# A change to a kernel

A Trainium2 kernel in raw Bass. Each change is traced through the code before it is run; then its result is given, and at the end why.

## The inputs

From the reference program:

~~~python
D_MODEL = 1024
BATCH = 1
SEQ = 256
DEPTH = 2
HEAD_DIM = 64
ROPE_DIM = HEAD_DIM // 4
ROPE_THETA = 500000.0
NORM_EPS = 1e-6
NEG_INF = -1e30
FORCE_SCORE = 1e6
NSA_HEADS = 8
NSA_KV_GROUPS = 2
NSA_HPG = NSA_HEADS // NSA_KV_GROUPS
CMP_LEN = 32
CMP_STRIDE = 16
SLC_BLOCK = 64
SLC_TOPK = 16
WINDOW = 512
FOX_HEADS = 8
Q_BLOCK = 128
SLC_SUB = 32
NSA_Q = NSA_HEADS * HEAD_DIM
NSA_KV = NSA_KV_GROUPS * HEAD_DIM
NSA_GATES = 3 * NSA_HEADS
FOX_W = FOX_HEADS * HEAD_DIM
A_SPLITS = (NSA_Q, NSA_KV, NSA_KV, NSA_KV, NSA_KV, NSA_KV, NSA_KV, NSA_GATES, FOX_W, FOX_W, FOX_W, FOX_HEADS)
IN_A_WIDTH = sum(A_SPLITS)
MIX_A_WIDTH = NSA_Q + FOX_W
GLA_HEADS = 4
GLA_DK = D_MODEL // 2
GLA_DV = D_MODEL
GLA_DK_HEAD = GLA_DK // GLA_HEADS
GLA_DV_HEAD = GLA_DV // GLA_HEADS
GLA_RANK = 16
GLA_TAU = 16.0
GLA_CHUNK = 64
C_SPLITS = (GLA_DK, GLA_DK, GLA_DV, GLA_DV, GLA_RANK)
IN_C_WIDTH = sum(C_SPLITS)
D_FF = ((8 * D_MODEL // 3 + 127) // 128) * 128
N_EXPERTS = 8
TOP_K = 2
~~~

The reference program's inputs, by name, type and shape:

~~~text
x: float32 [1, 256, 1024]
a_norm: float32 [1, 1024]
a_w_in: float32 [1, 1024, 2848]
a_q_norm: float32 [1, 64]
a_k_norm: float32 [1, 64]
a_pe_k: float32 [1, 32, 64]
a_pe_v: float32 [1, 32, 64]
a_cmp_k_w1: float32 [1, 2048, 64]
a_cmp_k_w2: float32 [1, 64, 64]
a_cmp_v_w1: float32 [1, 2048, 64]
a_cmp_v_w2: float32 [1, 64, 64]
a_gate_bias: float32 [1, 24]
a_fox_q_norm: float32 [1, 64]
a_fox_k_norm: float32 [1, 64]
a_fox_f_bias: float32 [1, 8]
a_w_out: float32 [1, 1024, 1024]
f_norm: float32 [1, 1024]
f_w_gate: float32 [1, 1024, 2816]
f_w_up: float32 [1, 1024, 2816]
f_w_down: float32 [1, 2816, 1024]
c_norm: float32 [1, 1024]
c_w_in: float32 [1, 1024, 3088]
c_w_a2: float32 [1, 16, 512]
c_b_a: float32 [1, 512]
c_o_norm: float32 [1, 256]
c_w_out: float32 [1, 1024, 1024]
m_norm: float32 [1, 1024]
m_router: float32 [1, 1024, 8]
m_w_gate: float32 [1, 8, 1024, 2816]
m_w_up: float32 [1, 8, 1024, 2816]
m_w_down: float32 [1, 8, 2816, 1024]
~~~

## The kernel

This version passes the check below. Parts that the changes do not touch are left out, as marked.

~~~python
from contextlib import ExitStack
import concourse.bass as bass
import numpy as np
from concourse import mybir
F32 = mybir.dt.float32
F32R = mybir.dt.float32r
BF16 = mybir.dt.bfloat16
I32 = mybir.dt.int32
U32 = mybir.dt.uint32
ALU = mybir.AluOpType
ACT = mybir.ActivationFunctionType
AX = mybir.AxisListType
P = 128
SEQ, DM = 256, 1024
NT = SEQ // P
NK = DM // P
HD = 64
# ... lines 18 to 25 left out
BLK = 512
# ... lines 27 to 29 left out
NE = 8
CAP = 128
TURN, GATHER = 4, 6
# ... lines 33 to 35 left out
GH = 4
# ... lines 37 to 45 left out
U_MOE = U_C_OUT + 2 * NK // UB
EXP_UNITS = NCH * CHUNK_UNITS
# ... lines 48 to 52 left out
C_ID, C_TRI, C_ONES, C_IOTA, C_LEV = 0, 128, 256, 384, 512
# ... lines 54 to 64 left out
R_NORM = 290
# ... lines 66 to 69 left out
R_END = R_PE + 2 * 16
# ... lines 71 to 115 left out
def trunk(nc, x_d, w_d, const_d, mask_d, small_d, comp_d, wa2_d, row_d, out_d):
    ctx = ExitStack()
    with ctx:
        def sb(name, shape, dt=F32):
            return ctx.enter_context(nc.sbuf_tensor(name, shape, dt))
# ... lines 121 to 126 left out
        hn = sb("hn", [P, NT, DM])
        hT_hi = sb("hT_hi", [P, NK, SEQ], F32R)
        hT_lo = sb("hT_lo", [P, NK, SEQ], F32R)
# ... lines 130 to 133 left out
        sml = sb("sml", [P, R_END])
        wa2 = sb("wa2", [32, 512])
        ss = sb("ss", [P, NT])
        rstd = sb("rstd", [P, NT])
        mhalf = sb("mhalf", [P, 32])
        esc = sb("esc", [P, 2, 512])
# ... lines 140 to 158 left out
        ident = cst[:, C_ID:C_ID + P]
        tri = cst[:, C_TRI:C_TRI + P]
        ones = cst[:, C_ONES:C_ONES + P]
        iota = cst[:, C_IOTA:C_IOTA + P]
        mident = msk[:, 1024:1024 + P]
        bank = [ctx.enter_context(nc.psum_tensor(f"bank{i}", [P, 512], F32)) for i in range(8)]
# ... lines 165 to 167 left out
        proj = [proj4[:, i, :, :] for i in (5, 0, 2, 3, 4, 1)]
# ... lines 169 to 230 left out
        arena_ctx.close()
        sg = sb("sg", [P, 2, CH])
# ... lines 233 to 252 stand in the diff
            assert tab_at[0] + n <= 600
            tab_at[0] += n
# ... lines 255 to 263 left out
        picked = cf(16).rearrange("p (t n) -> p t n", t=2)
        cur = cf(4).rearrange("p (w t) -> p w t", w=2)
        over = cf(2 * NE).rearrange("p (w n) -> p w n", w=2)
# ... lines 267 to 273 left out
        slot_token = cf(NE).bitcast(I32)
        token_id = cst[:, C_TOK:C_TOK + NT].bitcast(I32)
# ... lines 276 to 288 stand in the diff
        def turned_before(g):
            return sum(NT * NK if j in GAINED else NT * 2 for j in range(g))
        def gain_col(g, k):
            return R_ON + k % 2 if g == 4 else R_NORM + NK * GAINED[g] + k
        def turned_at(g, t, k):
            return turned_before(g) + (t * NK + k + 1 if g in GAINED else t * 2 + k // 4 + 1)
# ... lines 295 to 321 left out
        def _(sp):
# ... lines 323 to 328 left out
            sp.dma_start(sml[:, :], small_d[:, :]).then_inc(S["gain_in"], 16)
# ... lines 330 to 355 left out
            sp.wait_ge(S["route"], 1)
# ... lines 357 to 371 left out
        def _(pool):
            chain = [0]
            def link(ins):
                chain[0] += 1
                ins.then_inc(S["pool_chain"], 1)
                pool.wait_ge(S["pool_chain"], chain[0])
# ... lines 378 to 382 left out
            def norm(n):
                pool.wait_ge(S["ss"], NT * (n + 1))
                inv_root(rstd[:], ss[:], DM, NT, "rstd")
# ... lines 386 to 392 left out
            norm(1)
            norm(2)
# ... lines 395 to 403 stand in the diff
            nc.gpsimd.dma_start(table_d.rearrange("(p n) o -> p (n o)", p=P), tab_zero).then_inc(S["tables_zero"], 16)
            nc.gpsimd.dma_start(sums_d[Y_NONE:Y_NONE + 1, :], zero_row).then_inc(S["tables_zero"], 16)
# ... lines 406 to 410 left out
                                                 bass.IndirectOffsetOnAxis(table_at[:, 2 * w + t:2 * w + t + 1], 0),
                                                 token_id[:, t:t + 1], None).then_inc(S["table_out"], 16)
# ... lines 413 to 421 stand in the diff
                pool.wait_ge(S["xg_psum"], 2 * (n - 1))
                nc.gpsimd.indirect_dma_start(hn[:, n % 2, :], None, tokens_d[:, :],
# ... lines 424 to 434 left out
            for i in range(4):
                nc.gpsimd.indirect_dma_start(picks[:, i, :], None, sums_d[:, :],
# ... lines 437 to 439 left out
        def _(pe):
            mm = nc.tensor.matmul
# ... lines 442 to 456 left out
            def keep_busy(n, b):
                for _ in range(n):
                    mm(bank[b][:, :], mident, msk[:, 0:512], start=True, stop=True)
# ... lines 460 to 500 left out
            def in_group(cg):
                if cg >= 2:
                    pe.wait_ge(S["proj"], 2 * (cg - 1))
# ... lines 504 to 511 left out
            pe.wait_ge(S["proj"], 2)
            for v in range(2):
# ... lines 514 to 517 left out
                last.then_inc(S["kc_psum"], 1)
# ... lines 519 to 521 left out
            pe.wait_ge(S["blk"], 4)
# ... lines 523 to 787 left out
            pe.wait_ge(S["zb"], GH)
# ... lines 789 to 803 left out
            by_tile(U_C_IN, 5, (2, 3), None, (1, 4),
                    lambda: transposes(gm, 4, 0, lambda half: pe.wait_ge(S["mixed"], 2 * (half + 1))))
            by_tile(U_C_OUT, 0, C_OUT_BANKS[0], 4, (0, 4),
                    lambda: transposes(gm, 4, 1, lambda half: pe.wait_ge(S["mixed"], GH + 2 * (half + 1))))
# ... lines 808 to 810 left out
            keep_busy(3, 5)
            small_products(5, sw_router, bank[4][0:16, 0:SEQ]).then_inc(S["logitsT_psum"], 1)
            keep_busy(3, 5)
            pe.wait_ge(S["logitsT"], 1)
            for t in range(NT):
                last = mm(bank[4][:, SEQ + t * 8:SEQ + t * 8 + 8], hact[0:16, 0, t * P:(t + 1) * P],
                          cst[0:16, C_FOLD:C_FOLD + NE], start=True, stop=True)
            last.then_inc(S["logits"], 1)
            keep_busy(12, 5)
# ... lines 820 to 846 stand in the diff
                    if i < 2:
                        pe.wait_ge(S["ysb"], kth * 2 + half + 1)
                    mm(bank[DRAIN_BANKS[i]][:, :], combT[:, t, :], y_hi[:, half * BLK:(half + 1) * BLK],
                       start=True, stop=False)
                    mm(bank[DRAIN_BANKS[i]][:, :], combT[:, t, :], y_lo[:, half * BLK:(half + 1) * BLK],
                       start=False, stop=True).then_inc(S["scat"], 1)
            def expert(e, base, par, fresh=False, drain=False, second=False):
# ... lines 854 to 857 left out
                def m_gate_up(c, half):
                    w = split_unit(pos_g(c, half, fresh))
                    tokens = slice(par * P, (par + 1) * P)
                    for k in range(4 * half, 4 * half + 4):
                        last = mm3(bank[(par + c) % 2][:, :], hT_hi[:, k, tokens], hT_lo[:, k, tokens], *w(k % 4),
                                   k == 0, k == NK - 1)
                    last.then_inc(S["units_used"], 1)
                def m_hidden_T(c):
                    pe.wait_ge(S["m_hact"], e * NCH + (c + 1))
                    if c or not fresh:
                        pe.wait_ge(S["m_h2T"], e * NCH + c)
                    for j in range(2):
                        last = nc.tensor.transpose(bank[2][:, j * P:(j + 1) * P],
                                                   hact[:, (par + c) % 2, j * P:(j + 1) * P], ident)
                    last.then_inc(S["m_h2T_psum"], 1)
                def m_down(c):
                    w = split_unit(pos_d(c, drain))
                    pe.wait_ge(S["m_h2T"], e * NCH + (c + 1))
# ... lines 876 to 878 left out
                    for j in range(2):
                        for half in range(2):
                            last = mm3(bank[4 + half][:, :], h2_hi[:, (par + c) % 2, j * P:(j + 1) * P],
                                       h2_lo[:, (par + c) % 2, j * P:(j + 1) * P], *w(2 * j + half),
# ... lines 883 to 906 stand in the diff
                        half = c - GATHER - 1
                        pe.wait_ge(S[("rows_even", "rows_odd")[(e + 1) % 2]], 16 * ((e + 2) // 2))
                        turn_rows(half, (e + 1) % 2, (3, 7)[half])
                    if c >= 2 or not fresh:
                        m_down(c - 2)
                if drain:
                    m_hidden_T(NCH - 1)
                    m_down(NCH - 2)
                    m_down(NCH - 1)
# ... lines 916 to 926 stand in the diff
            with pe.Fori(NE, NE + OVER_ROUNDS) as e:
                with pe.If(n_over > e - NE):
                    expert(e, U_END, 0, fresh=True, drain=True, second=True)
        @block.scalar
        def _(act):
            A = nc.scalar.activation
            def norm(n, t):
# ... lines 934 to 939 left out
                A(hn[:, t, :], x[:, t, :], ACT.Square, accum_out=ss[:, t:t + 1]).then_inc(S["ss"], 1)
            def split(u):
# ... lines 942 to 944 left out
                nc.scalar.copy(whi[:, u % SPLIT, :, :], raw[:, u % RAW, :, :]).then_inc(S["w_hi"], 1)
            def turned(g, t):
                cols = slice(t * P, (t + 1) * P)
                for half in range(2):
                    src = bank[TURN_BANKS[g][t][half]]
                    act.wait_ge(S["hT_psum"], 4 * g + 2 * t + half + 1)
                    if g not in GAINED:
                        nc.scalar.copy(hT_hi[:, half * 4:half * 4 + 4, cols],
                                       src[:, :].rearrange("p (k n) -> p k n", k=4)).then_inc(S["hT_hi"], 1)
                        continue
                    for j in range(4):
                        k = half * 4 + j
                        gc = gain_col(g, k)
                        A(hT_hi[:, k, cols], src[:, j * P:(j + 1) * P], ACT.Copy, scale=sml[:, gc:gc + 1])\
                          .then_inc(S["hT_hi"], 1)
# ... lines 960 to 968 left out
            for parts, src in small_weights:
                nc.scalar.copy(parts[:, :, 0, :], src).then_inc(S["sw_hi"], 1)
            act.wait_ge(S["rstd"], 1)
            for cg in range(A_IN_CG):
# ... lines 973 to 975 left out
                for t in range(NT):
                    A(proj[cg][:, t, 0:w], bank[4 + 2 * (cg % 2) + t][:, 0:w], ACT.Copy, scale=rstd[:, t:t + 1])\
                      .then_inc(S["proj"], 1)
                if cg < A_IN_CG - 1:
                    split(2 * cg + 5)
                if cg == 2:
                    act.wait_ge(S["hid_in"], 1)
                    A(gel[0:HD, 1, 0:60], gel[0:HD, 2, 0:60], ACT.Tanh, scale=0.7978845608028654).then_inc(S["tanh"], 1)
                    act.wait_ge(S["gate_z"], 1)
                    A(gat, gat, ACT.Exp, scale=-1.0).then_inc(S["gate_e"], 1)
                    act.wait_ge(S["fox_z"], 1)
                    A(fz[:, 2, :], fz[:, 1, :], ACT.Exp, scale=-1.0).then_inc(S["act_chain"], 1)
                    act.wait_ge(S["act_chain"], 1)
                    A(fz[:, 3, :], fz[:, 2, :], ACT.Ln, bias=1.0).then_inc(S["fox_l"], 1)
# ... lines 990 to 995 left out
            A(sc, sc, ACT.Exp, scale=HD ** -0.5).then_inc(S["cmp_e"], 1)
# ... lines 997 to 1002 left out
            for u in range(AU):
# ... lines 1004 to 1008 left out
                for j in range(n):
                    last = A(pbuf[:, u % 2, j * kw:(j + 1) * kw], bank[SCORE_BANKS[u % 3]][:, j * kw:(j + 1) * kw], ACT.Exp,
                             scale=HD ** -0.5, bias=negm[:, seq_of(u), h0 + j:h0 + j + 1],
# ... lines 1012 to 1023 left out
            act.wait_ge(S["rstd"], 2)
            n_steps = len(steps)
            for i, (c, t) in enumerate(steps):
# ... lines 1027 to 1032 left out
                A(sg[:, i % 2, :], bank[i % 2][:, 0:CH], ACT.Silu, scale=rstd[:, t:t + 1]).then_inc(S["silu"], 1)
                if t and c < NCH - 1:
                    split(freed + 3)
                if i >= 1:
                    act.wait_ge(S["h2T_psum"], i)
                    nc.scalar.copy(h2_hi[:, (i - 1) % 2, :], bank[2][:, 0:CH]).then_inc(S["h2_hi"], 1)
# ... lines 1039 to 1042 left out
            nc.scalar.copy(h2_hi[:, (n_steps - 1) % 2, :], bank[2][:, 0:CH]).then_inc(S["h2_hi"], 1)
# ... lines 1044 to 1050 left out
            nc.scalar.copy(roots, bank[7][:, 0:SEQ]).then_inc(S["roots"], 1)
            split(U_C_IN + 3)
            act.wait_ge(S["z"], 1)
            for h in range(GH):
                A(gz.rearrange("p (t h n) -> p t h n", t=NT, h=GH)[:, :, h, :],
                  bank[4 + h // 2][:, h % 2 * SEQ:(h % 2 + 1) * SEQ].rearrange("p (t n) -> p t n", t=NT),
                  ACT.Identity, bias=sml[:, R_BA + h:R_BA + h + 1]).then_inc(S["zb"], 1)
            act.wait_ge(S["zb"], GH)
            A(ge, gz, ACT.Abs).then_inc(S["absz"], 1)
            act.wait_ge(S["absz"], 1)
            A(ge, ge, ACT.Exp, scale=-1.0).then_inc(S["act_chain"], 1)
            act.wait_ge(S["act_chain"], 2)
            A(ge, ge, ACT.Ln, bias=1.0).then_inc(S["soft"], 1)
            split(U_C_IN + 4)
            act.wait_ge(S["logd"], 1)
            A(ga, gz, ACT.Exp, scale=1.0 / 16.0).then_inc(S["decay"], 1)
            split(U_C_IN + 5)
            split(U_C_IN + 6)
            def vr(cg, only=None):
                half = cg % 2
                for t in range(NT) if only is None else (only,):
# ... lines 1072 to 1077 left out
                    A(dst, b[:, :], ACT.Copy if cg < 4 else ACT.Silu, scale=rstd[:, t:t + 1]).then_inc(S["gla_vr"], 1)
            def level_copy(l):
# ... lines 1080 to 1085 left out
                nc.scalar.copy(block_of(level_k(l), l - 1, 1), block_of(level_k(l - 1), l - 1, 1))                  .then_inc(S["lev_copy"], 1)
            def far_copy():
# ... lines 1088 to 1091 left out
                nc.scalar.copy(block_of(kfar, NLEV - 1, 1), block_of(level_k(NLEV - 1)[:, 0:512], NLEV - 1, 1))                  .then_inc(S["lev_copy"], 1)
# ... lines 1093 to 1117 left out
            nc.scalar.copy(far, bank[LEVEL_BANKS[NLEV]][:, :]).then_inc(S["far_sb"], 1)
# ... lines 1119 to 1128 left out
            split(U_MOE)
            turned(5, 0)
            norm(3, 0)
# ... lines 1132 to 1154 stand in the diff
                act.wait_ge(S["units_used"], U_MOE + (e + 1) * EXP_UNITS)
                if e:
                    act.wait_ge(S["y_stored"], 16 * e)
                for half in range(2):
                    nc.scalar.copy(ybuf[:, half * BLK:(half + 1) * BLK], bank[4 + half][:, :]).then_inc(S["y_out"], 1)
            def final_sums(e, used):
                act.wait_ge(S["units_used"], used)
                for half in range(2):
                    A(y_hi[:, half * BLK:(half + 1) * BLK], bank[4 + half][:, :], ACT.Copy, scale=gslot[:, 0:1])\
                      .then_inc(S["y_hi"], 1)
            def expert(e, base, par, loads, fresh=False, drain=False, second=False):
                def split_unit(pos):
# ... lines 1167 to 1171 left out
                                e * EXP_UNITS + (U_MOE + (max(pos - SPLIT + 1, 0) if second else pos - SPLIT + 1)))
                    nc.scalar.copy(whi[:, u % SPLIT, :, :], raw[:, u % RAW, :, :]).then_inc(S["w_hi"], 1)
                def hidden_turned(c):
# ... lines 1175 to 1183 stand in the diff
                    if c == 2 and not fresh:
                        store_sums(e - 1)
                    split_unit(pos_g(c, 0, fresh) + SPLIT)
                    act.wait_ge(S["units_used"], e * EXP_UNITS + (U_MOE + pos_g(c, 1, fresh) + 1))
                    A(sg[:, (par + c) % 2, :], bank[(par + c) % 2][:, 0:CH], ACT.Silu).then_inc(S["m_silu"], 1)
# ... lines 1189 to 1191 left out
                    if drain and c == TURN:
                        act.wait_ge(S["combT_psum"], e - NE + 2)
                        nc.scalar.copy(gslot[:, :], bank[6][:, 2 * P:2 * P + 1])
# ... lines 1195 to 1209 stand in the diff
            act.wait_ge(S["route"], 1)
            n_over = act.value_load(ovi[0:1, 0:1], min_val=0, max_val=OVER_ROUNDS)
            with act.Fori(NE, NE + OVER_ROUNDS) as e:
# ... lines 1213 to 1215 left out
        def _(dve):
            V = nc.vector
            chain = [0]
            def link(ins):
                chain[0] += 1
                ins.then_inc(S["dve_chain"], 1)
                dve.wait_ge(S["dve_chain"], chain[0])
            def bc(ap, axis, n):
                a = ap.unsqueeze(axis)
                shape = list(a.shape)
                shape[axis] = n
                return a.to_broadcast(shape)
            def split(u):
                dve.wait_ge(S["w_hi"], u + 1)
                V.tensor_tensor(wlo[:, u % SPLIT, :, :], raw[:, u % RAW, :, :], whi[:, u % SPLIT, :, :].bitcast(F32),
                                ALU.subtract).then_inc(S["w_lo"], 1)
            def turned(g, t):
                cols = slice(t * P, (t + 1) * P)
                for half in range(2):
                    src = bank[TURN_BANKS[g][t][half]]
                    if g not in GAINED:
                        at = (slice(None), slice(half * 4, half * 4 + 4), cols)
                        dve.wait_ge(S["hT_hi"], turned_at(g, t, half * 4))
                        V.tensor_tensor(hT_lo[at], src[:, :].rearrange("p (k n) -> p k n", k=4),
                                        hT_hi[at].bitcast(F32), ALU.subtract).then_inc(S["hT"], 1)
                        continue
                    dve.wait_ge(S["hT_hi"], turned_at(g, t, half * 4 + 3))
                    for j in range(4):
                        k = half * 4 + j
                        gc = gain_col(g, k)
# ... lines 1246 to 1288 left out
            for v in range(2):
                dve.wait_ge(S["kc_psum"], v + 1)
                src = bank[v][0:HD, :].rearrange("p (g n) -> p g n", g=NG)
                V.tensor_copy(kc2[0:HD, v, :, :], src).then_inc(S["kc"], 1)
                V.tensor_copy(kc2[HD:P, v, :, 0:SEQ - 1], src[:, :, 1:SEQ]).then_inc(S["kc"], 1)
            dve.wait_ge(S["kc"], 4)
            for v in range(2):
                for g in range(NG):
# ... lines 1297 to 1299 left out
                    V.tensor_tensor(blkT[:, v, 8:16, g, :], first[:, :, 1:NCMP + 1], bc(pe_[:, 8:16], 2, NCMP),
                                    ALU.add).then_inc(S["blk"], 1)
# ... lines 1302 to 1309 left out
            dve.wait_ge(S["proj"], 4)
            V.tensor_tensor(gat.rearrange("p (t n) -> p t n", t=NT), proj[1][:, :, 256:280],
                            bc(sml[:, R_GB:R_GB + 24], 1, NT), ALU.add).then_inc(S["gate_z"], 1)
# ... lines 1313 to 1324 left out
            V.tensor_tensor(uu, uu, xh, ALU.mult).then_inc(S["hid_in"], 1)
# ... lines 1326 to 1332 left out
            V.tensor_tensor(gel[0:HD, 3, 0:60], gel[0:HD, 1, 0:60], xh, ALU.mult).then_inc(S["gelu"], 1)
# ... lines 1334 to 1501 left out
            dve.wait_ge(S["zb"], GH)
            V.scalar_tensor_tensor(gz, gz, 0.0, ge, ALU.min, ALU.subtract).then_inc(S["logd"], 1)
# ... lines 1504 to 1506 left out
            def level_up(l):
# ... lines 1508 to 1516 left out
                if l == NLEV:
# ... lines 1518 to 1521 left out
                    V.tensor_tensor(block_of(kfar, l - 1, 0), block_of(level_k(l - 1)[:, 0:512], l - 1, 0),
                                    last[:, 0:GH, 1:2].to_broadcast([P, GH, 64]), ALU.mult).then_inc(S["lev"], 1)
# ... lines 1524 to 1531 left out
                V.tensor_tensor(total(l), pairs[:, :, 0], pairs[:, :, 1], ALU.mult).then_inc(S["dve_chain"], 1)
                chain[0] += 1
            def take_same():
                for t in range(NT):
                    dve.wait_ge(S["lev_psum"], t + 1)
                    V.tensor_tensor(att[:, t, :].rearrange("p (h n) -> p h n", h=GH),
                                    bank[4 + t][:, :].rearrange("p (h n) -> p h n", h=GH), bc(ident, 1, GH), ALU.mult)                     .then_inc(S["lev_taken"], 1)
            def take(l):
# ... lines 1540 to 1548 left out
                V.copy_predicated(dst, bc(mask, 1, NT * GH), src).then_inc(S["lev_taken"], 1)
            def mixed(t, heads_):
                dve.wait_ge(S["gla_rstd"], t + 1)
                for h in heads_:
# ... lines 1553 to 1555 left out
                    V.scalar_tensor_tensor(gm[:, t, h * 256:(h + 1) * 256], b[:, i % 2 * 256:(i % 2 + 1) * 256],
                                           ors[:, i:i + 1], gr[:, t, h * 256:(h + 1) * 256], ALU.mult, ALU.mult)                     .then_inc(S["mixed"], 1)
# ... lines 1558 to 1580 left out
            mixed(0, (0, 1))
            mixed(0, (2, 3))
            turned(4, 0)
            mixed(1, (0, 1))
            split(U_C_IN + 13)
            mixed(1, (2, 3))
# ... lines 1587 to 1592 left out
            residual(U_C_OUT, 1, 0, C_OUT_BANKS, 6)
            turned(5, 0)
            residual(U_C_OUT, 1, 1, C_OUT_BANKS, 6)
# ... lines 1596 to 1608 stand in the diff
                                     ALU.mult))
            for t in range(NT):
                link(V.max(mx[:, t, :], lg[:, t, :]))
                link(V.max_index(mxi[:, t, :], mx[:, t, :], lg[:, t, :]))
            link(V.tensor_copy(idf, mxi[:, :, :]))
            V.tensor_tensor(ee, mx[:, :, 1], mx[:, :, 0], ALU.subtract).then_inc(S["gap"], 1)
# ... lines 1615 to 1618 left out
            V.tensor_tensor(picked, oh[:, 0, :, :], oh[:, 1, :, :], ALU.add).then_inc(S["picked"], 1)
            def gates():
                dve.wait_ge(S["gap_exp"], 1)
                link(V.tensor_scalar(w12[:, :, 0], ee, 1.0, None, ALU.add))
                link(V.reciprocal(w12[:, :, 0], w12[:, :, 0]))
                link(V.tensor_tensor(w12[:, :, 1], w12[:, :, 0], ee, ALU.mult))
                link(V.memset(gate[:, :, :], 0.0))
                for t in range(NT):
# ... lines 1627 to 1640 stand in the diff
                link(V.tensor_tensor(osel, osel, bc(over[:, 0, :], 1, R), ALU.mult))
                for col in (slot, gate):
                    link(V.tensor_tensor(ovt, bc(col[:, :, 0:NE], 2, R), bc(osel, 1, NT), ALU.mult))
                    link(V.tensor_reduce(col[:, :, NE:NE + R], ovt, AX.X, ALU.add))
                link(V.tensor_scalar(slot[:, :, NE:NE + R], slot[:, :, NE:NE + R], -float(CAP), None, ALU.add))
                link(V.tensor_tensor(osel, osel, bc(iota[:, 0:NE], 1, R), ALU.mult))
                link(V.tensor_reduce(ovf[:, 1:1 + R], osel, AX.X, ALU.add))
                V.tensor_copy(ovi[:, :], ovf[0:1, :]).then_inc(S["route"], 1)
            def prepare(col, k, before_gates=None):
                V.tensor_copy(cur[:, 0, :].unsqueeze(2), slot[:, :, bass.ds(col, 1)]).then_inc(S["cur"], 1)
                dve.wait_ge(S["cur"], k * 2 + 1)
                V.tensor_scalar(disp[:, 0, :], iota, cur[:, 0, 0:1], None, ALU.is_equal)
                V.tensor_scalar(disp[:, 1, :], iota, cur[:, 0, 1:2], None, ALU.is_equal).then_inc(S["disp"], 1)
                if before_gates is not None:
                    before_gates()
                V.tensor_copy(cur[:, 1, :].unsqueeze(2), gate[:, :, bass.ds(col, 1)]).then_inc(S["cur"], 1)
            def positions():
# ... lines 1658 to 1660 left out
                link(V.tensor_tensor(spot, oh, bc(own, 1, 2), ALU.mult))
                link(V.tensor_reduce(four(rank_of), spot, AX.X, ALU.add))
                link(V.tensor_tensor(spot, oh, bc(bc(iota[:, 0:NE], 1, NT), 1, 2), ALU.mult))
                link(V.tensor_reduce(four(which), spot, AX.X, ALU.add))
                link(V.scalar_tensor_tensor(pos, rank_of, float(NE), which, ALU.mult, ALU.add))
                link(V.tensor_scalar(fits, rank_of, float(CAP), None, ALU.is_lt))
                dump = cst[:, C_DUMP:C_DUMP + 4]
                link(V.tensor_tensor(aim, pos, dump, ALU.subtract))
                link(V.tensor_tensor(aim, aim, fits, ALU.mult))
                V.tensor_tensor(table_at, aim, dump, ALU.add).then_inc(S["table_at"], 1)
                link(V.scalar_tensor_tensor(kept, which, float(NE - 1), fits, ALU.is_lt, ALU.mult))
                link(V.tensor_tensor(pos, pos, rank_of, ALU.subtract))
# ... lines 1673 to 1701 stand in the diff
            def sums_lower(kth):
                for half in range(2):
                    dve.wait_ge(S["y_hi"], kth * 2 + half + 1)
                    ys = slice(half * BLK, (half + 1) * BLK)
                    V.scalar_tensor_tensor(y_lo[:, ys], bank[4 + half][:, :], gslot[:, 0:1], y_hi[:, ys].bitcast(F32),
                                           ALU.mult, ALU.subtract).then_inc(S["ysb"], 1)
            def scattered(kth):
                for i in range(4):
                    t, half = i // 2, i % 2
                    dve.wait_ge(S["scat"], kth * 4 + i + 1)
                    xs = x[:, t, half * BLK:(half + 1) * BLK]
                    V.tensor_tensor(xs, xs, bank[DRAIN_BANKS[i]][:, :], ALU.add).then_inc(S["x_ready"], 1)
            def expert(e, base, par, fresh=False, drain=False, second=False):
                def split_unit(pos):
# ... lines 1716 to 1719 left out
                    V.tensor_tensor(wlo[:, u % SPLIT, :, :], raw[:, u % RAW, :, :],
                                    whi[:, u % SPLIT, :, :].bitcast(F32), ALU.subtract).then_inc(S["w_lo"], 1)
                def hidden_lower(c):
                    dve.wait_ge(S["m_h2_hi"], e * NCH + (c + 1))
                    V.tensor_tensor(h2_lo[:, (par + c) % 2, :], bank[2][:, 0:CH],
                                    h2_hi[:, (par + c) % 2, :].bitcast(F32), ALU.subtract).then_inc(S["m_h2T"], 1)
# ... lines 1726 to 1733 stand in the diff
                    split_unit(pos_g(c, 0, fresh) + SPLIT)
                    dve.wait_ge(S["m_silu"], e * NCH + (c + 1))
                    V.tensor_tensor(hact[:, (par + c) % 2, :], sg[:, (par + c) % 2, :],
                                    bank[(par + c) % 2][:, CH:2 * CH], ALU.mult).then_inc(S["m_hact"], 1)
                    split_unit(pos_g(c, 1, fresh) + SPLIT)
                    if c or not fresh:
                        hidden_lower(c - 1)
# ... lines 1741 to 1755 stand in the diff
                    hidden_lower(NCH - 1)
# ... lines 1757 to 1767 stand in the diff
            dve.wait_ge(S["route"], 1)
            n_over = dve.value_load(ovi[0:1, 0:1], min_val=0, max_val=OVER_ROUNDS)
# ... lines 1770 to 1772 left out
def pack_blocks(w):
    rows, cols = w.shape
    n = -(-cols // BLK)
    out = np.zeros((n, rows // P, P, BLK), np.float32)
    for c in range(n):
        part = w[:, c * BLK:(c + 1) * BLK]
        out[c, :, :, :part.shape[1]] = part.reshape(rows // P, P, -1)
    return out.reshape(-1, P, BLK)
# ... lines 1781 to 1791 left out
def layout(inp):
# ... lines 1793 to 1795 left out
    qa, kc, vc, ksl, vsl, kwn, vwn, ga, qb, kb, vb, fb = np.split(w, cut, axis=1)
# ... lines 1797 to 1807 left out
    for e in range(NE):
        blocks = pack_ffn(a(inp["m_w_gate"])[0, e], a(inp["m_w_up"])[0, e], a(inp["m_w_down"])[0, e])
        units = blocks.reshape(NCH, CHUNK_UNITS, UB, P, BLK).transpose(0, 1, 3, 2, 4).reshape(NCH, CHUNK_UNITS, P, -1)
        at = U_MOE + e * EXP_UNITS
# ... lines 1812 to 1814 left out
    for at, name in ((R_QN, "a_q_norm"), (R_KN, "a_k_norm"), (R_FQ, "a_fox_q_norm"), (R_FK, "a_fox_k_norm"),
                     (R_GB, "a_gate_bias"), (R_FB, "a_fox_f_bias")):
# ... lines 1817 to 1830 left out
    return {"x": a(inp["x"])[0], "weights": stream, "constants": constants(), "masks": masks(), "small": small,
            "compress": comp, "w_a2": np.tile(a(inp["c_w_a2"])[0], (2, 1)),
            "norm_row": np.tile(a(inp["m_norm"])[0], (P, 1))}
# ... lines 1834 to 1854 left out
~~~

## The check

Each version is built for the chip and then run in the instruction-level simulator with its race detector on. The run must end, and the outputs must be finite and agree with the reference within bounds. A version can fail by a data race, a semaphore race, a deadlock, NaN or inf, wrong values, a read of memory that it has not written, or a refusal by the build. The simulator fills memory that was never written with NaN and refuses most reads of bytes that still belong to an earlier tile.

## Change 1, to the kernel above

~~~diff
--- before.py
+++ after.py
@@ -233,20 +233,19 @@
         hact = sb("hact", [P, 2, CH])
         h2_hi = sb("h2_hi", [P, 2, CH], F32R)
         h2_lo = sb("h2_lo", [P, 2, CH], F32R)
-        hn_hi = sb("hn_hi", [P, NT, DM], F32R)
-        hn_lo = sb("hn_lo", [P, NT, DM], F32R)
+        picks = sb("picks", [P, 4, DM])
+        hng = sb("hng", [P, NT, DM])
         y_hi = sb("y_hi", [P, DM], F32R)
         y_lo = sb("y_lo", [P, DM], F32R)
-        disp = sb("disp", [P, NT, P], F32R)
+        disp = sb("disp", [P, NT, P])
         combT = sb("combT", [P, NT, P], F32R)
         gslot = sb("gslot", [P, 1])
         ybuf = sb("ybuf", [P, DM])
-        picks = sb("picks", [P, 4, DM])
         mtab = sb("mtab", [P, 600])
         tokens_d = nc.dram_tensor("tokens", (SEQ, DM), F32, kind="Internal").ap()
         sums_d = nc.dram_tensor("sums", (Y_NONE + 1, DM), F32, kind="Internal").ap()
         table_d = nc.dram_tensor("table", (TABLE, 1), I32, kind="Internal").ap()
-        hng, norm_row, zero_row = picks[:, 0:NT, :], picks[:, 3, :], picks[0:1, 2, :]
+        norm_row, zero_row = picks[:, 3, :], picks[0:1, 2, :]
         tab_at = [0]
         def cf(n):
             a_ = mtab[:, tab_at[0]:tab_at[0] + n]
@@ -276,13 +275,13 @@
         NAMES = """x_in x_in1 ident_in gain_in const_in tile0 late_in w_hi w_lo units_used x_ready ss rstd root_diag roots_psum roots
             hT_psum hT_hi hT sw_hi sw_lo
             dve_chain act_chain pool_chain
-            hn_lo hn_hi y_hi xg_tmp xg_hi h2_hi m_h2_hi proj kc_psum kc blk hid hid_in tanh gelu cmp2
+            y_hi xg_hi h2_hi m_h2_hi proj kc_psum kc blk hid hid_in tanh gelu cmp2
             cmp2_sb kcmp_ss kcmp_rstd kcmp kcmpT_psum kcmpT vrep vbd head_ss head_rstd head_done gate_z
             gate_e fox_z fox_l fox_lf cum aug headT_psum headT foxT_psum foxT cmp_s cmp_d cmp_e cmp_p
             cmp_pT_psum cmp_pT cmp_o scores rowmax probs probsT_psum probsT pv o_done gu silu hact h2T_psum
             h2T a1 a1_sb z zb absz soft logd decay gla_qk gla_vr lev lev_copy lev_psum lev_taken far_sb gla_o gla_ss
-            gla_rstd mixed first_rows logitsT_psum logitsT logits gap gap_exp picked rank route disp
-            combT_psum combT rows_psum rows xg_psum xg cur m_silu m_hact m_h2T_psum m_h2T ysb scat out
+            gla_rstd mixed first_rows logitsT_psum logitsT logits gap gap_exp picked rank count route disp
+            combT_psum combT xg_psum xg cur m_silu m_hact m_h2T_psum m_h2T ysb scat out
             norm_row zeroed tables_zero hng tokens_out table_at table_out slot_token rows_even rows_odd y_out y_stored sums_at picks_in""".split()
         S = {n: sem(n) for n in NAMES}
         s_loaded = [sem(f"loaded{i}") for i in range(RAW)]
@@ -395,9 +394,12 @@
             for t in range(NT):
                 pool.wait_ge(S["gla_ss"], GH * (t + 1))
                 inv_root(ors[:, t * GH:(t + 1) * GH], oss[:, t * GH:(t + 1) * GH], 256, GH, "gla_rstd")
+            pool.wait_ge(S["mixed"], NT * GH)
+            nc.gpsimd.dma_start(norm_row, row_d[:, :]).then_inc(S["norm_row"], 16)
             norm(3)
-            pool.wait_ge(S["hn_hi"], NT)
-            nc.gpsimd.dma_start(norm_row, row_d[:, :]).then_inc(S["norm_row"], 16)
+            pool.wait_ge(S["hng"], NT)
+            for t in range(NT):
+                nc.gpsimd.dma_start(tokens_d[t * P:(t + 1) * P, :], hng[:, t, :]).then_inc(S["tokens_out"], 16)
             nc.gpsimd.memset(tab_zero, 0).then_inc(S["zeroed"], 1)
             nc.gpsimd.memset(zero_row, 0.0).then_inc(S["zeroed"], 1)
             pool.wait_ge(S["zeroed"], 2)
@@ -413,9 +415,6 @@
             pool.wait_ge(S["table_out"], 64)
             nc.gpsimd.dma_start(slot_token, table_d[0:NE * CAP, :].rearrange("(p e) o -> p (e o)", e=NE))\
               .then_inc(S["slot_token"], 16)
-            pool.wait_ge(S["hng"], NT)
-            for t in range(NT):
-                nc.gpsimd.dma_start(tokens_d[t * P:(t + 1) * P, :], hng[:, t, :]).then_inc(S["tokens_out"], 16)
             pool.wait_ge(S["tokens_out"], 16 * NT)
             pool.wait_ge(S["slot_token"], 16)
             def fetch_rows(n):
@@ -820,27 +819,24 @@
             pe.wait_ge(S["picked"], 1)
             mm(bank[1][:, 0:8], tri, picked[:, 0, :], start=True, stop=True)
             mm(bank[1][:, 8:16], ones, picked[:, 0, :], start=True, stop=False)
-            mm(bank[1][:, 8:16], tri, picked[:, 1, :], start=False, stop=True)
-            mm(bank[1][:, 16:24], ones, picked[:, 0, :], start=True, stop=False)
-            mm(bank[1][:, 16:24], ones, picked[:, 1, :], start=False, stop=True).then_inc(S["rank"], 1)
-            def gather_rows(j, k):
+            mm(bank[1][:, 8:16], tri, picked[:, 1, :], start=False, stop=True).then_inc(S["rank"], 1)
+            mm(bank[0][:, 0:8], ones, picked[:, 0, :], start=True, stop=False)
+            mm(bank[0][:, 0:8], ones, picked[:, 1, :], start=False, stop=True).then_inc(S["count"], 1)
+            def dispatch(k):
+                pe.wait_ge(S["hng"], NT)
                 pe.wait_ge(S["disp"], k + 1)
                 for half in range(2):
-                    c = slice(half * BLK, (half + 1) * BLK)
-                    for t in range(NT):
-                        mm(bank[6 + half][:, :], disp[:, t, :], hn_hi[:, t, c], start=(t == 0), stop=False)
-                        last = mm(bank[6 + half][:, :], disp[:, t, :], hn_lo[:, t, c], start=False, stop=(t == NT - 1))
-                    last.then_inc(S["rows_psum"], 1)
+                    for j in range(4):
+                        c = slice((half * 4 + j) * P, (half * 4 + j + 1) * P)
+                        for t in range(NT):
+                            last = mm(bank[(3, 7)[half]][:, j * P:(j + 1) * P], hng[:, t, c], disp[:, t, :],
+                                      start=(t == 0), stop=(t == NT - 1))
+                    last.then_inc(S["xg_psum"], 1)
             def turn_rows(half, rows, b):
                 for j in range(4):
                     c = slice((half * 4 + j) * P, (half * 4 + j + 1) * P)
                     last = nc.tensor.transpose(bank[b][:, j * P:(j + 1) * P], hn[:, rows, c], ident)
                 last.then_inc(S["xg_psum"], 1)
-            def gather(j, half):
-                pe.wait_ge(S["rows"], j * 2 + half + 1)
-                if half:
-                    pe.wait_ge(S["xg_tmp"], j * 2 + 1)
-                turn_rows(half, 0, 3)
             def scatter(kth):
                 for i in range(4):
                     t, half = i // 2, i % 2
@@ -883,24 +879,23 @@
                                        first and j == 0, final and j == 1)
                     last.then_inc(S["units_used"], 1)
                 if second:
-                    gather_rows(e - NE + 1, e - NE + 2)
-                    gather(e - NE + 1, 0)
-                    gather(e - NE + 1, 1)
-                pe.wait_ge(S["xg"], (e + 1) * 2)
+                    dispatch(e - NE + 2)
                 for c in range(NCH):
                     if c >= 2 or not fresh:
                         pe.wait_ge(S["m_hact"], e * NCH + (c - 1))
-                    m_gate_up(c, 0)
-                    m_gate_up(c, 1)
+                    for half in range(2):
+                        if c == 0:
+                            pe.wait_ge(S["xg"], e * 2 + half + 1)
+                        m_gate_up(c, half)
                     if c or not fresh:
                         m_hidden_T(c - 1)
                     if drain and c == TURN:
                         pe.wait_ge(S["disp"], e - NE + 3)
                         pe.wait_ge(S["cur"], (e - NE + 2) * 2 + 2)
                         for t in range(NT):
-                            nc.tensor.transpose(bank[6][:, t * P:(t + 1) * P], disp[:, t, :].bitcast(F32), ident)
+                            nc.tensor.transpose(bank[6][:, t * P:(t + 1) * P], disp[:, t, :], ident)
                         for t in range(NT):
-                            last = mm(bank[6][:, 2 * P:2 * P + 1], disp[:, t, :].bitcast(F32), cur[:, 1, t:t + 1],
+                            last = mm(bank[6][:, 2 * P:2 * P + 1], disp[:, t, :], cur[:, 1, t:t + 1],
                                       start=(t == 0), stop=(t == NT - 1))
                         last.then_inc(S["combT_psum"], 1)
                     if not drain and c in (GATHER + 1, GATHER + 2):
@@ -916,11 +911,7 @@
                     pe.wait_ge(S["combT"], e - NE + 2)
                     scatter(e - NE + 1)
             keep_busy(4, 5)
-            pe.wait_ge(S["hn_lo"], 2)
-            gather_rows(0, 0)
-            gather(0, 0)
-            gather(0, 1)
-            keep_busy(7, 5)
+            dispatch(0)
             for e in range(NE):
                 expert(e, U_MOE + e * EXP_UNITS, e % 2, fresh=(e == 0), drain=(e == NE - 1))
             n_over = pe.value_load(ovi[0:1, 0:1], min_val=0, max_val=OVER_ROUNDS)
@@ -1132,23 +1123,13 @@
             split(U_MOE + 1)
             turned(5, 1)
             norm(3, 1)
-            act.wait_ge(S["rstd"], 4)
-            for t in range(NT):
-                A(hn_hi[:, t, :], x[:, t, :], ACT.Copy, scale=rstd[:, t:t + 1]).then_inc(S["hn_hi"], 1)
+            act.wait_ge(S["logitsT_psum"], 1)
+            nc.scalar.copy(hact[0:16, 0, :], bank[4][0:16, 0:SEQ]).then_inc(S["logitsT"], 1)
             split(U_MOE + 2)
             act.wait_ge(S["gap"], 1)
             A(ee, ee, ACT.Exp).then_inc(S["gap_exp"], 1)
-            def gathered_rows(j):
-                for half in range(2):
-                    act.wait_ge(S["rows_psum"], j * 2 + half + 1)
-                    nc.scalar.copy(hn[:, 0, half * BLK:(half + 1) * BLK], bank[6 + half][:, :]).then_inc(S["rows"], 1)
-            def gathered(j, par, half):
-                act.wait_ge(S["xg_tmp"], j * 2 + half + 1)
-                nc.scalar.copy(hT_hi[:, half * 4:half * 4 + 4, par * P:(par + 1) * P],
-                               esc[:, half, :].rearrange("p (k n) -> p k n", k=4)).then_inc(S["xg_hi"], 1)
-            def fetched(n, half):
+            def fetched(n, par, half):
                 act.wait_ge(S["xg_psum"], n * 2 + half + 1)
-                par = n % 2
                 nc.scalar.copy(hT_hi[:, half * 4:half * 4 + 4, par * P:(par + 1) * P],
                                bank[(3, 7)[half]][:, :].rearrange("p (k n) -> p k n", k=4)).then_inc(S["xg_hi"], 1)
             def store_sums(e):
@@ -1175,9 +1156,8 @@
                     act.wait_ge(S["m_h2T_psum"], e * NCH + (c + 1))
                     nc.scalar.copy(h2_hi[:, (par + c) % 2, :], bank[2][:, 0:CH]).then_inc(S["m_h2_hi"], 1)
                 if second:
-                    gathered_rows(e - NE + 1)
-                    gathered(e - NE + 1, par, 0)
-                    gathered(e - NE + 1, par, 1)
+                    for half in range(2):
+                        fetched(e, par, half)
                     for pos in range(SPLIT):
                         split_unit(pos)
                 for c in range(NCH):
@@ -1195,15 +1175,14 @@
                         nc.scalar.copy(combT[:, :, :], bank[6][:, 0:2 * P].rearrange("p (t n) -> p t n", t=NT))\
                           .then_inc(S["combT"], 1)
                     if not drain and c in (GATHER + 2, GATHER + 3):
-                        fetched(e + 1, c - GATHER - 2)
+                        fetched(e + 1, 1 - par, c - GATHER - 2)
                     if c >= 2 or not fresh:
                         split_unit(pos_d(c - 2, drain) + SPLIT)
                 if drain:
                     hidden_turned(NCH - 1)
                     final_sums(e, (e + 1) * EXP_UNITS + U_MOE)
-            gathered_rows(0)
-            gathered(0, 0, 0)
-            gathered(0, 0, 1)
+            for half in range(2):
+                fetched(0, 0, half)
             for e in range(NE):
                 first = U_MOE + e * EXP_UNITS
                 expert(e, first, e % 2, lambda pos: 16 * ((first + pos) // RAW + 1), fresh=(e == 0), drain=(e == NE - 1))
@@ -1596,13 +1575,11 @@
             split(U_MOE + 1)
             turned(5, 1)
             dve.wait_ge(S["rstd"], 4)
-            def tokens_lower(t):
-                dve.wait_ge(S["hn_hi"], t + 1)
-                V.scalar_tensor_tensor(hn_lo[:, t, :], x[:, t, :], rstd[:, t:t + 1], hn_hi[:, t, :].bitcast(F32),
-                                       ALU.mult, ALU.subtract).then_inc(S["hn_lo"], 1)
-            dve.wait_ge(S["logitsT_psum"], 1)
-            V.tensor_copy(hact[0:16, 0, :], bank[4][0:16, 0:SEQ]).then_inc(S["logitsT"], 1)
-            tokens_lower(0)
+            def normed(t):
+                V.scalar_tensor_tensor(hng[:, t, :], x[:, t, :], rstd[:, t:t + 1], norm_row, ALU.mult, ALU.mult)\
+                 .then_inc(S["hng"], 1)
+            dve.wait_ge(S["norm_row"], 16)
+            normed(0)
             dve.wait_ge(S["logits"], 1)
             for t in range(NT):
                 link(V.tensor_scalar(lg[:, t, :], bank[4][:, SEQ + 8 * t:SEQ + 8 * t + 8], rstd[:, t:t + 1], None,
@@ -1627,14 +1604,15 @@
                     link(V.tensor_scalar(gate[:, t, 0:8], oh[:, 0, t, :], w12[:, t, 0:1], None, ALU.mult))
                     link(V.scalar_tensor_tensor(gate[:, t, 0:8], oh[:, 1, t, :], w12[:, t, 1:2], gate[:, t, 0:8],
                                                 ALU.mult, ALU.add))
-            tokens_lower(1)
+            normed(1)
             dve.wait_ge(S["rank"], 1)
             dve.wait_ge(S["picked"], 1)
             link(V.tensor_tensor(slot[:, :, 0:8], bank[1][:, 0:16].rearrange("p (t n) -> p t n", t=NT), picked, ALU.mult))
-            V.tensor_scalar(over[:, 0, :], bank[1][:, 16:24], float(CAP), None, ALU.is_gt)
             link(V.tensor_scalar(slot[:, :, 0:8], slot[:, :, 0:8], -1.0, None, ALU.add))
             def overflow():
                 R = OVER_ROUNDS
+                dve.wait_ge(S["count"], 1)
+                link(V.tensor_scalar(over[:, 0, :], bank[0][:, 0:8], float(CAP), None, ALU.is_gt))
                 link(V.tensor_tensor_scan(over[:, 1, :], ones[:, 0:8], over[:, 0, :], 0.0, ALU.mult, ALU.add))
                 V.tensor_copy(ovf[:, 0:1], over[:, 1, 7:8])
                 link(V.tensor_tensor(osel, bc(over[:, 1, :], 1, R), bc(iota[:, 1:R + 1], 2, NE), ALU.is_equal))
@@ -1673,29 +1651,14 @@
                 link(V.scalar_tensor_tensor(pos, pos, float(-Y_NONE), kept, ALU.add, ALU.mult))
                 V.tensor_scalar(sums_at, pos, float(Y_NONE), None, ALU.add).then_inc(S["sums_at"], 1)
                 link(V.tensor_tensor(four(w_kept), four(kept), w12.rearrange("p t w -> p w t"), ALU.mult))
-            def normed(t):
-                dve.wait_ge(S["norm_row"], 16)
-                V.scalar_tensor_tensor(hng[:, t, :], x[:, t, :], rstd[:, t:t + 1], norm_row, ALU.mult, ALU.mult)\
-                 .then_inc(S["hng"], 1)
             def combine(w, t):
                 i = 2 * w + t
                 dve.wait_ge(S["picks_in"], 64)
                 dve.wait_ge(S["x_ready"], X_MOE + i)
                 V.scalar_tensor_tensor(x[:, t, :], picks[:, i, :], w_kept[:, i:i + 1], x[:, t, :], ALU.mult, ALU.add)\
                  .then_inc(S["x_ready"], 1)
-            def gathered(j, half):
-                dve.wait_ge(S["xg_psum"], half + 1 if j is None else (j + NE - 1) * 2 + half + 1)
-                gc = R_NORM + NK * 3 + 4 * half
-                V.tensor_tensor(esc[:, half, :].rearrange("p (k n) -> p k n", k=4),
-                                bank[3][:, :].rearrange("p (k n) -> p k n", k=4),
-                                bc(sml[:, gc:gc + 4], 2, P), ALU.mult).then_inc(S["xg_tmp"], 1)
-            def gathered_lower(n, par, half):
+            def fetched_lower(n, par, half):
                 at = (slice(None), slice(half * 4, half * 4 + 4), slice(par * P, (par + 1) * P))
-                dve.wait_ge(S["xg_hi"], n * 2 + half + 1)
-                V.tensor_tensor(hT_lo[at], esc[:, half, :].rearrange("p (k n) -> p k n", k=4),
-                                hT_hi[at].bitcast(F32), ALU.subtract).then_inc(S["xg"], 1)
-            def fetched_lower(n, half):
-                at = (slice(None), slice(half * 4, half * 4 + 4), slice(n % 2 * P, (n % 2 + 1) * P))
                 dve.wait_ge(S["xg_hi"], n * 2 + half + 1)
                 V.tensor_tensor(hT_lo[at], bank[(3, 7)[half]][:, :].rearrange("p (k n) -> p k n", k=4),
                                 hT_hi[at].bitcast(F32), ALU.subtract).then_inc(S["xg"], 1)
@@ -1726,8 +1689,7 @@
                 if second:
                     prepare(e, e - NE + 2)
                     for half in range(2):
-                        gathered(e - NE + 1, half)
-                        gathered_lower(e, par, half)
+                        fetched_lower(e, par, half)
                     for pos in range(SPLIT):
                         split_unit(pos)
                 for c in range(NCH):
@@ -1741,15 +1703,13 @@
                     if fresh and not drain:
                         if c == 0:
                             positions()
-                        if c in (1, 2):
-                            normed(c - 1)
                         if c == TURN + 1:
-                            dve.wait_ge(S["rows_psum"], 2)
+                            dve.wait_ge(S["xg_psum"], 2)
                             prepare(NE - 1, 1)
                     if drain and not fresh and c in (6, 7, 8, 9):
                         combine((c - 6) // 2, c % 2)
                     if not drain and c in (GATHER + 2, GATHER + 3):
-                        fetched_lower(e + 1, c - GATHER - 2)
+                        fetched_lower(e + 1, 1 - par, c - GATHER - 2)
                     if c >= 2 or not fresh:
                         split_unit(pos_d(c - 2, drain) + SPLIT)
                 if drain:
@@ -1757,11 +1717,9 @@
                     sums_lower(e - NE + 1)
                     scattered(e - NE + 1)
             prepare(0, 0, gates)
+            for half in range(2):
+                fetched_lower(0, 0, half)
             split(U_MOE + 2)
-            gathered(None, 0)
-            gathered_lower(0, 0, 0)
-            gathered(None, 1)
-            gathered_lower(0, 0, 1)
             overflow()
             for e in range(NE):
                 expert(e, U_MOE + e * EXP_UNITS, e % 2, fresh=(e == 0), drain=(e == NE - 1))
~~~

### Trace

1. Hunks, in order.
- Buffers: `hn_hi`, `hn_lo` removed; `picks` moved up; `hng` becomes its own [P,2,1024] tensor; `disp` becomes F32. `norm_row` = `picks[:,3,:]`, `zero_row` = `picks[0:1,2,:]`.
- Semaphores: `hn_lo hn_hi xg_tmp rows_psum rows` removed, `count` added.
- Pool: the `norm_row` load moves before `norm(3)`, behind `mixed` ≥ 8; the `tokens_d` stores move up behind `hng` ≥ 2.
- PE: the count matmuls move to `bank[0][:, 0:8]` with `count`; `dispatch` writes banks 3 and 7 from `hng` and `disp`; `gather_rows` and `gather` go; the `xg` wait is split per half.
- ACT: takes the `logitsT` copy; `fetched` takes `par`; `gathered*` go.
- - DVE: `normed(0)` and `normed(1)` move before `prepare(0, 0, gates)`; `overflow` reads bank 0 after `count`; `fetched_lower` replaces `gathered*`; `prepare(NE - 1, 1)` now waits on `xg_psum` ≥ 2.

2. Space and legality. Before: `hn_hi` + `hn_lo` + `picks` = 8 + 8 + 16 KiB. After: `picks` + `hng` = 16 + 8 KiB, so the total shrinks. In `dispatch`, the stationary operand `hng[:, t, c]` is [128,128] F32, the moving operand `disp[:, t, :]` is [128,128] F32, and the output is 128 fp32 columns inside one bank. DVE writes plain F32 into `disp`. The moved Pool DMAs are F32 to F32 with no PSUM operand. All legal.

3. Does the early `norm_row` load land on live arena bytes? The tensors after `arena_ctx.close()` can reuse the addresses of the layer's temporaries. The new order puts `picks` where `hn_hi` and `hn_lo` stood: both are 16 KiB, placed after `h2_lo`. So `picks[:,3,:]` covers the bytes of the former `hn_lo[:,1,:]`, which were first written after `rstd` ≥ 4. The load now waits only `mixed` ≥ `NT * GH` = 8. `mixed` reads `gr` and `ors` and writes `gm`. PE still reads `gm` in `transposes(gm, 4, 1, ...)` after `mixed` reaches 6 and 8. If `gm` lay under `picks[:,3,:]`, this would race; if `gr` or an earlier temporary does, the wait covers it. The arena layout is in left-out lines, so the overlap cannot be formed here. `hng` is written after `rstd` ≥ 4, which follows the residual adds and therefore every reader of `gm`.

4. `hng` writers and readers. DVE waits `rstd` ≥ 4 and `norm_row` ≥ 16, then `normed(0)` raises `hng` to 1 and `normed(1)` to 2. Pool and `dispatch` both wait `hng` ≥ 2. Nothing rewrites `hng`, so later `dispatch` calls and the `tokens_d` stores read stable data. The `picks` gathers overwrite `norm_row` on Pool, after Pool's own wait `hng` ≥ 2, which closes that write-after-read. `zero_row` is a different slice from `norm_row`.

5. Cycle test. Pool: `mixed` 8, load, `norm(3)` needs `ss` ≥ 8 from ACT, `rstd` becomes 4, then `hng` ≥ 2. `normed(1)` sits after `logits`. `logits` needs `logitsT` from ACT, which needs `logitsT_psum` from PE, which needs `turned(5, 1)` on ACT and DVE; both come before the new waits in their queues. ACT's `split(U_MOE + 2)` overwrites a `whi` slot and needs earlier `units_used` counts, not DVE's `split(U_MOE + 2)`, which now follows `fetched_lower(0, ...)`. `gates()` needs `gap_exp`, which ACT issues before `fetched(0, ...)`. `positions()` needs nothing from Pool. No cycle.

6. ACT's `logitsT` copy writes `hact[0:16, 0, :]` and reads bank 4, columns 0:256. PE's fold matmuls write bank 4 only after `logitsT` ≥ 1, and DVE reads it after `logits`. The bank has one user at a time.

7. Banks 0 and 1. The Trainium skill, "PSUM — Partial Sum Buffer", states that two engines on one bank and quadrant collide even at disjoint columns. DVE reads bank 1 after `rank`; the count matmuls that follow write bank 0 instead. Earlier readers of bank 0 (`turned(5, t)` and the residuals, if they use it) precede `picked` on DVE. DVE's `turned` waits on ACT's `hT_hi`. The next write of bank 0 is `m_gate_up(0, 0)` of expert 0 (`par` + `c` = 0), behind `xg` ≥ 1. DVE runs `fetched_lower(0, 0, 0)`, `fetched_lower(0, 0, 1)`, `split(U_MOE + 2)`, then `overflow()`.

8. Is DVE's read of `bank[0][:, 0:8]` in `overflow()` ordered before that PE write? `xg` = 1 comes from `fetched_lower(0, 0, 0)`, which DVE issues before `overflow()`. `m_gate_up(0, 0)` begins with `w = split_unit(pos_g(0, 0, True))`. The first position is unit `U_MOE`, whose `w_lo` comes from `split(U_MOE)`. DVE issues that before the printed `split(U_MOE + 1)` and `turned(5, 1)`, long before routing. `m_gate_up(0, 1)` needs `xg` ≥ 2 and its own unit. Even if that unit were `U_MOE + 2`, its `w_lo` increment still precedes `overflow()`. The `m_hact` wait is skipped, since `c` = 0 and `fresh` is true. `keep_busy(7, 5)` is gone. Every PE wait before the bank 0 write is therefore met by DVE instructions that precede `overflow()`. `count` ≥ 1 orders the DVE read only after the count matmuls. No increment follows that read which PE waits on: `link` increments `dve_chain`, and `route` is not awaited before expert 0.

9. Does the passing code hide the same pattern? There, `over[:, 0, :]` was read from `bank[1][:, 16:24]` before `prepare(0, 0, gates)`, followed by a linked instruction, so `disp` and `xg` came after it. The diff moves the read past the `xg` increments and onto the bank that expert 0 fills first. PE's `mm3` into `bank[0][:, :]` with start at `k == 0` and DVE's `tensor_scalar` on columns 0:8 touch the same bytes with nothing between them. In time, PE starts after `xg` = 1 while DVE still runs two instructions, so DVE most likely reads gate sums in place of counts.

10. Remaining places.
- `xg_psum`: `dispatch(0)` gives 1, 2; `turn_rows` for experts 1 to 7 gives 3 to 16; round `e` = 8 gives 17, 18, and `fetched(8, 0, half)` waits 17, 18. `xg` for `e` = 8 waits 17, 18. The counts agree.
- `par`: `1 - par` equals `(e + 1) % 2` in the main loop.
- Accumulation in `dispatch`: each `j` closes its group before the next start, which clears bits and not data.
- `disp` rewrite: `prepare(NE - 1, 1)` waits `xg_psum` ≥ 2, after the last `dispatch(0)` matmul; the skill's TensorE page has matmuls ending in program order.
- Bank 7 in overflow rounds: if `DRAIN_BANKS` holds 3 or 7, `scattered` precedes `prepare` on DVE; the constant is left out.
- Values: `hng` = x·rstd·`m_norm` already carries the gain that `gathered` applied.

11. Weighing. Step 8 gives an unordered pair on bank 0 on every schedule, as long as `split_unit` waits only on `w_lo`-type counts, which all precede `overflow()`. The arena overlap in step 3 is only possible and would also be a data race. The forecast is a data race between the read in `overflow()` and expert 0's first gate/up matmul.

Verdict before the run: it fails with a data race (chance of passing: 12 in 100).

### Result

The version failed with a data race.

~~~text
PsumBankConflict: PSUM bank conflict (core 0): DVE READ(bank0) and the earlier PE WRITE(bank0) both use PSUM bank 0, partitions 0-31, and nothing orders them: the earlier instruction is PE instruction #2310 and engine DVE is only synchronized with PE instructions through #2298.
Prior Instruction I-3431 :  PE Matmult out=[dt.float32@bank0_set:[[512, 128], [1, 512]]] in=[dt.float32r@whi_set+5632:[[6144, 128], [1, 512]], dt.float32r@hT_lo_set+768:[[2048, 128], [1, 128]]] start_tensor_calc=False stop_tensor_calc=False tile_size=(128, 128) tile_position=(0, 0)  update:S[units_used]++1
Current Instruction I-11137 : DVE TensorScalarPtr wait:S[count]>=1 out=[dt.float32@mtab_set+154:[[600, 128], [1, 8]]] in=[dt.float32@bank0_set:[[512, 128], [1, 8]], 128] op0=AluOpType.is_gt reverse0=False op1=AluOpType.bypass reverse1=False apply_transpose=False is_tensor_scalar_addr=False is_scalar_tensor_tensor=False is_tensor_tensor_scan=False negate_second_output=False  update:S[dve_chain]++1
~~~

## Trying a fix

Step 8 found this: PE #2310 is expert 0's gate/up write of `bank[0]`, and `overflow()` reads its columns 0:8 with DVE synchronized only through #2298. The read must complete before `xg` reaches 1; placing it before `fetched_lower(0, 0, half)` keeps `count` and bank 0.

~~~diff
--- before.py
+++ after.py
@@ -1612,6 +1612,4 @@
             def overflow():
                 R = OVER_ROUNDS
-                dve.wait_ge(S["count"], 1)
-                link(V.tensor_scalar(over[:, 0, :], bank[0][:, 0:8], float(CAP), None, ALU.is_gt))
                 link(V.tensor_tensor_scan(over[:, 1, :], ones[:, 0:8], over[:, 0, :], 0.0, ALU.mult, ALU.add))
                 V.tensor_copy(ovf[:, 0:1], over[:, 1, 7:8])
@@ -1718,4 +1716,6 @@
                     scattered(e - NE + 1)
             prepare(0, 0, gates)
+            dve.wait_ge(S["count"], 1)
+            link(V.tensor_scalar(over[:, 0, :], bank[0][:, 0:8], float(CAP), None, ALU.is_gt))
             for half in range(2):
                 fetched_lower(0, 0, half)
~~~

The linked read completes before DVE issues either increment of `xg`, and PE waits `xg` ≥ 1 before writing bank 0. The `count` matmuls come before `dispatch(0)` and wait on nothing later, so no cycle arises. The `link` count stays consistent, since it is taken in code order. Risk remains in what the first race hid: the overflow rounds, left-out `DRAIN_BANKS`, and the later `picks` traffic; their printed counts agree. Chance of passing: 85 in 100.

The patched version passed the check.

The run confirms that the moved read no longer conflicts with expert 0; the patched version was not run on a chip. The patch cures the fault, and gives up only the read's place after `fetched_lower`. "The read must complete before `xg` reaches 1" is true only while `xg` is what holds expert 0's bank 0 write back: a PE wait on an increment that follows the read would also do.

## Why change 1 failed

The Trainium skill, "PSUM — Partial Sum Buffer", gives the deciding rule: two engines on one bank and quadrant must be ordered, whatever columns they touch. A wait on `count` orders the read against the matmuls that made the counts, not against the next PE write of the bank, which needs an order of its own.

Before the change, the read stood ahead of `prepare(0, 0, gates)` and was followed by a linked instruction, so `disp` and `xg` came after it. A chip would be harmed (not run): a collision error with wrong data, or gate sums read as counts.

The trace in hindsight. Step 8 decided it, and its conclusion holds: `xg` = 1 was raised before `overflow()`. Its sentence "No increment follows that read which PE waits on" is true only up to expert 0's first write of bank 0: `m_hact` is raised after the read, but PE first waits on it after that write. It rested in part on left-out lines: PE's `split_unit` and `pos_g` are not printed, so "The first position is unit `U_MOE`" was a guess. The run settled what mattered, since a matmul of expert 0 ran unordered with the read. Step 5's claim about the waits of ACT's `split` also rested on left-out lines. The doubts of step 3 (arena bytes under `norm_row`) and step 10 (`DRAIN_BANKS`) concern lines the repair leaves alone; the patched version raised no race there in the simulator.

To carry over. When a change moves a PSUM result to another bank or moves its read later in the queue, find the next write to that bank by another engine and check that this write, or an instruction ahead of it in its queue, waits on an increment that is ordered after the read. A wait on the producer orders the read against the earlier write, not against the next.
